# A change to a kernel

A Trainium2 kernel in raw Bass. Each change is traced through the code before it is run; then its result is given, and at the end why.

## The inputs

From the reference program:

~~~python
D_MODEL = 1024
BATCH = 1
SEQ = 512
DEPTH = 1
HEAD_DIM = 64
HEADS_PER_GROUP = 4
DILATED_GROUPS = ((128, 1), (512, 4), (2048, 16))
N_GROUPS = len(DILATED_GROUPS)
N_ATTN_HEADS = N_GROUPS * HEADS_PER_GROUP
ATTN_WIDTH = N_ATTN_HEADS * HEAD_DIM
ATTN_OUT_WIDTH = HEADS_PER_GROUP * HEAD_DIM
ROT_DIM = HEAD_DIM // 4
ROPE_THETA = 500000.0
BLOCK = 128
POOL_WINDOWS = (2, 4, 8, 16)
POOL_GROUP_WIDTH = 128
POOL_WIDTH = len(POOL_WINDOWS) * POOL_GROUP_WIDTH
N_BRANCHES = 2
IN_WIDTH = 3 * ATTN_WIDTH + POOL_WIDTH + N_BRANCHES * D_MODEL
D_FF = 2816
RMS_EPS = 1e-6
DEPTH_2 = 2
CHUNK = 64
N_MIXERS = 2
N_HEADS = 16
HEAD_DIM_2 = D_MODEL // N_HEADS
IDX_HEADS = 8
IDX_DIM = 64
TOPK_MAX = 256
Q_BLOCK = 128
ROPE_THETA_2 = 10000.0
SSM_GROUP = 16
N_GROUPS_2 = D_MODEL // SSM_GROUP
SSM_STATE = 64
CONV_W = 3
EPS = 1e-6
NEG = -1e30
N_ATTN = (DEPTH_2 + 1) // 2
N_SSM = DEPTH_2 // 2
IN_COLS = 3 * D_MODEL + IDX_HEADS * IDX_DIM + IDX_DIM + IDX_HEADS
def setup_inputs(seed=0):
    out = dict(first_inputs(seed))
    for name, value in second_inputs(seed + 1).items():
        if name != "x":
            out[name + "_2"] = value
    return out
def setup_inputs(seed=0):
    import zlib
    import numpy as np
    out = dict(_drawn_inputs(seed))
    spreads = {}
    factors = {'ffn1_norm': 5.332,
     'mix_norm': 5.013,
     'pool_scale': 5.573,
     'ffn2_norm': 6.749,
     'norm_mix_2': 8.0,
     'norm_ffn_2': 6.393,
     'attn_q_gain_2': 8.0,
     'attn_k_gain_2': 8.0,
     'ssm_a_re_2': 64.0,
     'ssm_a_im_2': 35.64,
     'ssm_log_dt_2': 43.32,
     'ssm_b_re_2': 46.888,
     'ssm_b_im_2': 48.896,
     'ssm_c_re_2': 46.64,
     'ssm_c_im_2': 51.92,
     'ffn_conv_b_2': 6.872}
    for name, (base, spread) in spreads.items():
        noise = np.random.default_rng([zlib.crc32(name.encode()), seed]).standard_normal(out[name].shape)
        drawn = base * np.exp(spread * noise) if base else spread * noise
        out[name] = __import__('jax').numpy.asarray(drawn.astype(out[name].dtype))
    for name, factor in factors.items():
        out[name] = (out[name] * factor).astype(out[name].dtype)
    return out
~~~

## The kernel

This version passes the check below. Parts that the changes do not touch are left out, as marked.

~~~python
from contextlib import ExitStack
import numpy as np
import concourse.bass as bass
from concourse import mybir
F32 = mybir.dt.float32
I32 = mybir.dt.int32
ALU = mybir.AluOpType
ACT = mybir.ActivationFunctionType
AX = mybir.AxisListType
P = 128
T = 512
D = 1024
KC = D // P
F = 2816
FC = F // P
# ... lines 16 to 22 left out
NP = FC // 2
HALF = T // 2
HD = 64
# ... lines 26 to 44 left out
    def add(name, a):
        a = np.asarray(a, np.float32)
        if a.ndim == 1:
            a = a[:, None]
        full = np.zeros((P, a.shape[1]), np.float32)
        full[:a.shape[0]] = a
        start = sum(x.shape[1] for x in parts)
        CONST[name] = (start, start + full.shape[1])
        parts.append(full)
# ... lines 54 to 97 left out
NK = T // STRIDE
# ... lines 99 to 101 left out
VROWS = {}
VTILES = 6
def vector_rows():
    at = 0
# ... lines 106 to 116 left out
def vector_columns(inputs):
    rows = np.zeros((VTILES * P, P), np.float32)
    def put(at, x):
        x = np.asarray(x).reshape(-1, P)
        rows[at:at + x.shape[0]] = x
# ... lines 122 to 127 left out
    for name in ("attn_q_gain_2", "attn_k_gain_2"):
        gain = np.asarray(inputs[name]).reshape(2, HD // 2)
        put(VROWS[name], np.tile(gain, (2, 1)))
        put(VROWS[name + " swapped"], np.tile(gain[::-1], (2, 1)))
    return np.ascontiguousarray(rows.reshape(VTILES, P, P).transpose(2, 0, 1))
def glu_events():
    events = [(1, 0, "P1"), (1, 0, "P5")] + [("plain", p, w) for p in range(2) for w in range(2)]
    events += [(1, 0, name) for name in ("P6", "P7", "P2", "P4", "P3")] + [(1, 1, name) for name in PAIR_ORDER]
    return events + [(b, w, name) for b in (2, 3) for w in range(2) for name in PAIR_ORDER]
# ... lines 137 to 151 stand in the diff
        return events + [("tile", m) for m in range(KC)]
    for q in range(KC // 2):
        events += [("down", q, name) for name in ("P1", "P6", "P7", "P5", "slot0", "slot1", "P2", "P4", "P3")]
    return events
GLU = {name: n + 1 for n, name in enumerate(glu_events())}
EVENTS = [{name: n + 1 for n, name in enumerate(ffn_events(k))} for k in range(4)]
FFN_SLOTS = [FC + (3 * (KC // 2) if k in STRASSEN_DOWN else KC) for k in range(4)]
# ... lines 159 to 167 stand in the diff
G_MIXED0 = running([4 * NP if k in STRASSEN_DOWN else 0 for k in range(4)])
M1_SLOTS, M1_TILES = 3 + 6 + 8 + 2 + 3 + 4, 12 + 7 * 6 + 7 * 8 + 4 + 16 + 7 * 4
# ... lines 170 to 174 left out
SLOT0, TILE0 = {}, {}
# ... lines 176 to 181 left out
NORM_OF_FFN = (0, 2, 5, 7)
STAGES = ("ffn0", "mix1", "ffn1", "mix2", "ffn2", "ssm", "ffn3")
def slot_frees():
    frees = {}
    def put(n, e):
        frees[n] = e
    for k in range(4):
# ... lines 189 to 195 stand in the diff
                    put(n + FC + 3 * q + g, e + EVENTS[k]["down", q, name])
            continue
        n, e = n + FC, e + EVENTS[k]["tile", 0] - 1
# ... lines 199 to 248 left out
def build(nc, a, out, stop=None):
    ctx = ExitStack()
    with ctx:
        def sb(name, shape, dt=F32):
            return ctx.enter_context(nc.sbuf_tensor(name, shape, dt))
# ... lines 254 to 256 left out
        hT = sb("hT", [P, KC, T])
        ring = sb("ring", [P, RING, SLOT])
# ... lines 259 to 262 left out
        poolw = sb("poolw", [P, 4, P])
        acc = sb("acc", [P, T])
        sq = sb("sq", [P, 2, T])
        rs = sb("rs", [P, T])
        norm_small = sb("norm_small", [P, 6 * NB])
# ... lines 268 to 273 stand in the diff
            return const[0:rows, lo:hi]
# ... lines 275 to 294 left out
        hx = phase[:, FC * T:FC * T + 3 * (KC // 2) * HALF].rearrange("p (s c t) -> p s c t", s=3, c=KC // 2)
        quadrants = [act_t[:, 2 * w:2 * w + 2, :].rearrange("p j t -> p (j t)") for w in range(2)]
        convolved = [[sq[:, 0, :], sq[:, 1, :]], [acc[:, :], rs[:, :]]]
        cond_wide = ps[:, 5:7, :].rearrange("p b t -> p (b t)")
# ... lines 299 to 322 stand in the diff
            return phase[:, at + HALF * s:at + HALF * (s + 1)]
# ... lines 324 to 354 left out
        tile_done = sem("tile_done")
# ... lines 356 to 367 left out
        silu_done = sem("silu_done")
# ... lines 369 to 408 left out
        taps = sem("conv_taps")
        base_tap = sem("conv_base")
        combined = sem("weights_combined")
# ... lines 412 to 414 left out
        in_copied = sem("inner_first_products_copied")
        in_mixed = sem("inner_tokens_combined")
        quad = sem("quadrant_steps")
        last_copied = sem("first_quadrants_copied")
# ... lines 419 to 456 left out
        def down_pe(pe, k, after_half=None):
            n0, e0 = SLOT0[f"ffn{k}"], TILE0[f"ffn{k}"]
            norm, p0 = NORM_OF_FFN[k], FC * k
            nd = n0 + FC
            for q in range(4):
                for s in range(2):
                    slot_wait(pe, nd + 2 * q + s)
                    for t in range(2):
                        m = 2 * q + t
# ... lines 466 to 471 stand in the diff
                            if q == 0 and t == 0:
                                pe.wait_ge(gated, p0 + 2 * (f // 2) + 2)
# ... lines 474 to 480 left out
        def up_blocks(n):
            x = ring[:, n % RING, 0:SLOT_W].rearrange("p (j c x) -> p j c x", j=2, c=KC // 2)
            return x[:, 0, :, 0:P], x[:, 1, :, 0:P], x[:, 0, :, P:], x[:, 1, :, P:]
# ... lines 484 to 486 left out
        def mixes(n, chunks):
            x = ring[:, n % RING, SLOT_W:].rearrange("p (s c x) -> p s c x", s=3, c=KC // 2)
            return x[:, 0, 0:chunks], x[:, 1, 0:chunks], x[:, 2, 0:chunks]
# ... lines 490 to 494 left out
        def combine(pool, i, blocks, sums):
# ... lines 496 to 500 left out
            pool.tensor_tensor(a21, a11, a21, ALU.subtract).then_inc(combined, 1)
# ... lines 502 to 511 stand in the diff
            for p in range(NP):
# ... lines 513 to 516 left out
                for w in INNER if p else ():
                    pool.wait_ge(tile_done, e0 + EVENTS[k][("up", p - 1, w, "P3") if p > 1 else ("up", 0, 1, "P1")])
# ... lines 519 to 530 left out
        def h_mix_dve(dve, k):
# ... lines 532 to 534 left out
            t1, t2, t4 = (hx[:, s] for s in range(3))
            dve.wait_ge(h_ready, h0 + KC // 2)
            dve.tensor_tensor(t1, b12, b11, ALU.subtract).then_inc(h_mixed, 1)
            dve.wait_ge(h_ready, h0 + KC)
            dve.wait_ge(h_mixed, i + T1_AT)
            dve.tensor_tensor(t2, b22, t1, ALU.subtract).then_inc(h_mixed, 1)
            dve.tensor_tensor(b12, b22, b12, ALU.subtract).then_inc(h_mixed, 1)
# ... lines 542 to 549 stand in the diff
            if p == 0:
                return QUADS0[k] + Q_FIRST * w + FIRST_STEP[name]
            return quad_pair(k, p, PAIR_STEP[w, name])
        def quad_down(k, q, step):
            return QUADS0[k] + Q_UP + Q_DOWN * q + step
# ... lines 555 to 576 stand in the diff
            right = {"P1": lambda c: hT[:, c, 0:HALF], "P2": lambda c: hT[:, KC // 2 + c, 0:HALF],
                     "P3": lambda c: hT[:, KC // 2 + c, HALF:], "P4": lambda c: hx[:, 2, c],
                     "P5": lambda c: hx[:, 0, c], "P6": lambda c: hx[:, 1, c], "P7": lambda c: hT[:, c, HALF:]}
            bank_of = {"P1": 0, "P2": 0, "P6": 1, "P7": 2, "P4": 2, "P5": 3, "P3": 3}
            def inner(p, w, name):
                b11, b12, b21, b22 = inner_right(w)
                t1, t2, t4 = inner_sums(k, w)[0]
                tokens = {"P1": b11, "P2": b21, "P3": b22, "P4": t4, "P5": t1, "P6": t2, "P7": b12}[name]
# ... lines 585 to 596 stand in the diff
                    mm = pe.matmul(ps[:, inner_bank(w), at:at + P], left[:, c], tokens[:, c],
                                   start=(name == "P1" and c == 0), stop=(c == 1), skip_group_check=True)
                mm.then_inc(tile_done, 1)
            def first_result_read(p, w):
                if k >= 2:
                    pe.wait_ge(last_copied, FC * (k - 2) + 2 * p + w + 1)
                elif w == 0:
                    pe.wait_ge(silu_done, FC * k + 2 * p + 1)
# ... lines 605 to 611 stand in the diff
                        continue
# ... lines 613 to 622 stand in the diff
                        pe.wait_ge(quad, quad_up(k, p, w, "P7" if name == "P4" else "P5"))
                    if p >= 1 and name == "P3":
# ... lines 625 to 638 stand in the diff
                        mm = pe.matmul(ps[:, 4 * w + bank_of[name], 0:HALF], left[:, c], right[name](c),
                                       start=(opens and c == 0), stop=(c == KC // 2 - 1), skip_group_check=True)
                    mm.then_inc(tile_done, 1)
        def strassen_down_pe(pe, k, between=None):
# ... lines 643 to 647 left out
            for q in range(KC // 2):
                bank_of = {name: 4 * (q % 2) + b for name, b in
                           (("P1", 0), ("P2", 0), ("P6", 1), ("P7", 2), ("P4", 2), ("P5", 3), ("P3", 3))}
                for half, names in enumerate((("P1", "P6", "P7", "P5"), ("P2", "P4", "P3"))):
                    for g, (lo, hi) in enumerate(GROUPS):
                        n, last = n0 + 3 * q + g, hi == NP
                        if half == 0:
# ... lines 655 to 664 stand in the diff
                                elif name == "P6":
                                    pe.wait_ge(quad, quad_down(k, q - 2, 1))
# ... lines 667 to 670 left out
                            if name == "P4" and g == 0:
                                pe.wait_ge(quad, quad_down(k, q, 4))
                            if name == "P3" and g == 0:
                                pe.wait_ge(quad, quad_down(k, q, 5))
                            if name in COMBINED_AT:
                                pe.wait_ge(combined, COMBINED0[k] + COMBINED_UP + 4 * (3 * q + g) + COMBINED_AT[name])
# ... lines 677 to 688 left out
        def first_step(dve, k, w, step):
# ... lines 690 to 692 left out
            dve.wait_ge(tile_done, TILE0[f"ffn{k}"] + EVENTS[k]["up", 0, w, name])
# ... lines 694 to 696 left out
            elif step == 2:
                dve.wait_ge(quad, quad_up(k, 0, w, "P6"))
                ins = dve.tensor_tensor(c22, u, ps[:, bank + 2, 0:HALF], ALU.add)
            elif step == 3:
                dve.wait_ge(quad, quad_up(k, 0, w, "P7"))
# ... lines 702 to 705 left out
            ins.then_inc(quad, 1)
        def pair_step(dve, k, p, step):
# ... lines 708 to 714 stand in the diff
                dve.wait_ge(quad, quad_pair(k, p, n))
            def inner(w, lo, hi):
                return ps[:, inner_bank(w), lo * P:hi * P]
# ... lines 718 to 724 stand in the diff
                after(1)
                x = u[:, P:].rearrange("p (s t) -> p s t", s=3)
                add(x, x, v6.unsqueeze(1).to_broadcast([P, 3, P]))
            if step in (3, 4):
# ... lines 729 to 735 stand in the diff
                add(g[1][:, P:], b1, v7)
# ... lines 737 to 755 left out
            if step in (15, 16):
                w = step - 15
# ... lines 758 to 771 stand in the diff
            t1, t2, t4 = (gx(r, s) for s in range(3))
            dve.wait_ge(gated, FC * k + 2 * r + 2)
            dve.tensor_tensor(t1, b12, b11, ALU.subtract).then_inc(g_mixed, 1)
            dve.wait_ge(g_mixed, i + T1_AT)
            dve.tensor_tensor(t2, b22, t1, ALU.subtract).then_inc(g_mixed, 1)
            dve.tensor_tensor(b12, b22, b12, ALU.subtract).then_inc(g_mixed, 1)
# ... lines 778 to 784 stand in the diff
            act.wait_ge(tile_done, TILE0[f"ffn{k}"] + EVENTS[k]["up", p, w, "P5"])
            act.activation(inner_v(k, w), ps[:, inner_bank(w), 0:P], ACT.Copy).then_inc(in_copied, 1)
        def strassen_silu_act(act, k, after=lambda p: None):
            e0, p0 = TILE0[f"ffn{k}"], FC * k
            def first(p, w):
                act.wait_ge(tile_done, e0 + EVENTS[k]["up", p, w, "P1"])
                if p >= 1:
                    act.wait_ge(quad, quad_up(k, p - 1, w, "P3"))
                act.activation(u2[:, w, :], ps[:, 4 * w, 0:HALF], ACT.Copy).then_inc(u_copied, 1)
            def silu(p):
                x = quadrants[0]
                act.wait_ge(tile_done, e0 + EVENTS[k]["up", p, 0, "P2"])
# ... lines 797 to 805 stand in the diff
                if p == 0:
# ... lines 807 to 811 left out
                else:
# ... lines 813 to 819 stand in the diff
                        for n in (2, 3):
                            ada_load(act, k, n + 3)
                silu(p)
                after(p)
                if p == 0:
# ... lines 825 to 831 stand in the diff
            def product(p, part):
                g = gT[:, 4 * p * HALF:4 * (p + 1) * HALF]
                dve.wait_ge(silu_done, p0 + 2 * p + part + 1)
                if part == 0:
# ... lines 836 to 842 stand in the diff
                    for step in range(1, 6):
# ... lines 844 to 851 left out
                    h_inner_dve(dve, k, ("t3",))
                    product(p, 1)
# ... lines 854 to 868 stand in the diff
                after(p)
            g_mix_last_dve(dve, k)
        def strassen_down_act(act, k, after=lambda q: None):
# ... lines 872 to 878 stand in the diff
            e0 = TILE0[f"ffn{k}"]
            u, c22 = u2[:, 0, :], u2[:, 1, :]
            for q in range(KC // 2):
# ... lines 882 to 884 left out
                def done(name):
                    dve.wait_ge(tile_done, e0 + EVENTS[k]["down", q, name])
# ... lines 887 to 896 left out
                dve.tensor_tensor(u, u, ps[:, bank + 1, 0:HALF], ALU.add).then_inc(quad, 1)
                dve.wait_ge(quad, at(1))
                quadrant(two, 0, u).then_inc(quad, 1)
                quadrant(one, 1, u).then_inc(quad, 1)
                slab(1)
                done("P7")
                dve.tensor_tensor(c22, u, ps[:, bank + 2, 0:HALF], ALU.add).then_inc(quad, 1)
# ... lines 904 to 907 left out
                dve.wait_ge(quad, at(4))
                dve.tensor_tensor(c22, c22, ps[:, bank + 3, 0:HALF], ALU.add).then_inc(quad, 1)
                dve.wait_ge(quad, at(5))
                quadrant(two, 1, c22).then_inc(quad, 1)
                slab(3)
                done("P2")
                quadrant(one, 0, ps[:, bank, 0:HALF]).then_inc(quad, 1)
# ... lines 915 to 948 left out
        def residual_dve(dve, n, tile, bank_of, factor, after=None, squares=True):
# ... lines 950 to 1083 left out
        def shift_act(act, n, first, shift, after=None):
# ... lines 1085 to 1099 left out
        def ada_load(act, l, s):
            if s >= SLABS:
                return
            if s >= 3:
                act.wait_ge(ada_step, SLABS * l + s - 2)
            act.dma_start(ada_slab[s % 3], a["ada_w_2"][l, s * P:(s + 1) * P, :]).then_inc(slab_loaded[s % 3], 16)
        def ada_slab_dve(dve, l, s):
            slab, at = ada_slab[s % 3], SLABS * l + s
            dve.wait_ge(slab_loaded[s % 3], 16 * (SLABS // 3 * l + s // 3 + 1))
            if s in (0, 4):
                dve.wait_ge(cond_done, 2 * l + (1 if s == 0 else 2))
            cond = cond_wide if 4 <= s < 4 * NP else cond_row
            dve.tensor_tensor_reduce(slab, slab, cond, 1.0, vcol[:, 1, at:at + 1], ALU.mult, ALU.add,
                                     mod[:, at:at + 1]).then_inc(ada_step, 1)
# ... lines 1114 to 1126 left out
        def out_combine_pool(pool, at, n, q, steps=range(4)):
# ... lines 1128 to 1143 left out
        def out_mix_dve(dve, at, c, b11, b12, b21, b22, t1, t2, t4, steps=range(4)):
# ... lines 1145 to 1203 left out
                def done(n):
                    dve.wait_ge(tile_done, e + 7 * q + n)
# ... lines 1206 to 2000 left out
        def mix2_act(act):
# ... lines 2002 to 2028 left out
            for t in range(17):
                if t >= 1:
# ... lines 2031 to 2034 left out
                    act.activation(rbuf[v % 2][:, :], ps[:, 4 + v % 2, :], ACT.Sqrt, bias=C("eps"),
                                   scale=1.0 / HD).then_inc(s_hroot, 1)
# ... lines 2037 to 2048 left out
            for st in range(NU2 + 3):
# ... lines 2050 to 2065 left out
                if st >= 3 and UNITS2[st - 3][1] == NB - 1:
                    pair = UNITS2[st - 3][0]
# ... lines 2068 to 2199 left out
        def conv_weight(l, tap, half, p):
            row = l * 3 + tap
            at = (row % 2) * 2 * FC + half * FC
            return vcol[:, 2 + row // 2, bass.ds(p + at, 1)] if not isinstance(p, int) else \
                vcol[:, 2 + row // 2, at + p:at + p + 1]
        def conv_bias(l, half, p):
            at = l * 2 * FC + half * FC
            return vcol[:, 5, bass.ds(p + at, 1)] if not isinstance(p, int) else vcol[:, 5, at + p:at + p + 1]
        def strassen_conv_act(act, k):
            e0, p0, l = TILE0[f"ffn{k}"], FC * k, k - 2
            def first(p, w):
                act.wait_ge(tile_done, e0 + EVENTS[k]["up", p, w, "P1"])
                if p >= 1:
                    act.wait_ge(quad, quad_up(k, p - 1, w, "P3"))
                act.activation(u2[:, w, :], ps[:, 4 * w, 0:HALF], ACT.Copy).then_inc(u_copied, 1)
# ... lines 2215 to 2272 stand in the diff
                first_step(dve, k, 0, step)
            first_step(dve, k, 1, 1)
# ... lines 2275 to 2279 left out
            first_step(dve, k, 1, 4)
            h_inner_dve(dve, k, ("t2",))
# ... lines 2282 to 2302 stand in the diff
            row = l * 3 + tap
            at = (row % 2) * 2 * FC + half * FC + f
            return vcol[:, 2 + row // 2, at:at + 1]
        def conv_bias(l, half, f):
            at = l * 2 * FC + half * FC + f
            return vcol[:, 5, at:at + 1]
# ... lines 2309 to 2320 left out
        DECAY, TURNS = 0, 1
# ... lines 2322 to 2420 left out
        def ssm_prepare_dve(dve):
# ... lines 2422 to 2428 left out
            def product(out, x, y):
                tt("T1", x + "R", y + "R", ALU.mult)
                tt("KK", x + "I", y + "I", ALU.mult)
                tt(out + "R", "T1", "KK", ALU.subtract)
                tt("T1", x + "R", y + "I", ALU.mult)
                tt("KK", x + "I", y + "R", ALU.mult)
                tt(out + "I", "T1", "KK", ALU.add)
# ... lines 2436 to 2532 left out
        def ssm_turned_act(act, step):
            act.wait_ge(s_par, step + 1)
            if step == 0:
                for n in range(2):
                    for b in range(2):
                        act.activation(CT[n][:, 4 * b:4 * b + 4, :],
                                       ps[:, 4 + 2 * n + b, :].rearrange("p (c s) -> p c s", c=4), ACT.Copy,
                                       scale=1.0 - 2.0 * n).then_inc(s_parc, 1)
# ... lines 2541 to 2737 left out
            def product(b, w, name):
                n, i = n3 + 2 * b + w, 4 * (2 * (b - 1) + w)
                bank = 4 * w + {"P1": 0, "P2": 0, "P6": 1, "P7": 2, "P4": 2, "P5": 3, "P3": 3}[name]
                if name == "P1":
                    slot_wait(pe, n)
                    if b == 1 and w == 0:
                        pe.wait_ge(s_pre, 4 * SSM_UNITS)
                    elif b == 1:
                        pe.wait_ge(s_glu, 2)
                    elif w == 0:
                        pe.wait_ge(s_sig, SIG0 + 2 * (b - 2) + 1)
                    else:
                        pe.wait_ge(s_glu, GATED0 + 3 * (b - 2) + 1)
                if b == 1 and w == 0 and name in ("P7", "P5"):
                    pe.wait_ge(s_g, SSM_UNITS)
                if b >= 2 and name in ("P6", "P7", "P5"):
                    pe.wait_ge(o_quad, glu_step(b - 1, w, {"P6": 1, "P7": 4, "P5": 5}[name]))
                if name == "P2":
                    pe.wait_ge(o_copied, 8 + 2 * (b - 1) + w + 1)
                if name == "P4":
                    pe.wait_ge(o_quad, glu_step(b, w, 2))
                if name == "P3":
                    pe.wait_ge(o_quad, glu_step(b, w, 3))
                if name in COMBINED_AT:
                    pe.wait_ge(o_combined, 32 + i + COMBINED_AT[name])
                left = left_of(out_blocks(n), mixes(n, KC // 2))[name]
                for c in range(KC // 2):
                    if b == 1 and w == 0 and name in MIXED_OF:
                        pe.wait_ge(o_mixed, 4 * (2 * (KC // 2) + c) + MIXED_OF[name])
                    mm = pe.matmul(ps[:, bank, 0:HALF], left[:, c], glu_right(name, c),
                                   start=(name in ("P1", "P6", "P7", "P5") and c == 0), stop=(c == KC // 2 - 1),
                                   skip_group_check=True)
                mm.then_inc(tile_done, 1)
# ... lines 2771 to 2830 left out
                act.wait_ge(tile_done, e3 + GLU[b, w, "P1"])
# ... lines 2832 to 2836 left out
                act.wait_ge(tile_done, e3 + GLU[b, 0, "P2"])
# ... lines 2838 to 2907 left out
                dve.wait_ge(tile_done, e3 + GLU[b, w, ("P6", "P7", "P5", "P4", "P3")[step - 1]])
# ... lines 2909 to 2941 left out
                dve.wait_ge(tile_done, e3 + GLU[b, 1, "P2"])
# ... lines 2943 to 3220 left out
~~~

## The check

Each version is built for the chip and then run in the instruction-level simulator with its race detector on. The run must end, and the outputs must be finite and agree with the reference within bounds. A version can fail by a data race, a semaphore race, a deadlock, NaN or inf, wrong values, a read of memory that it has not written, or a refusal by the build. The simulator fills memory that was never written with NaN and refuses most reads of bytes that still belong to an earlier tile.

## Change 1, to the kernel above

~~~diff
--- before.py
+++ after.py
@@ -137,15 +137,16 @@
 STRASSEN_DOWN = (0, 1, 3)
 PAIR_ORDER = ("P1", "P6", "P7", "P5", "P2", "P4", "P3")
 GROUPS = ((0, 4), (4, 8), (8, 11))
-INNER = (2, 3)
+INNER = (2, 3, 4)
 def pair_steps(p):
     if p == 0:
         order = [(w, name) for name in ("P1", "P2") for w in range(2)]
         return order + [(w, name) for w in range(2) for name in ("P6", "P7", "P5", "P4", "P3")]
-    order = [(0, "P1"), (1, "P1")] + [(w, name) for w in INNER for name in ("P1", "P6", "P7", "P5")]
-    order += [(0, "P5"), (0, "P2")] + [(2, name) for name in ("P2", "P4", "P3")] + [(1, "P5")]
-    order += [(3, name) for name in ("P2", "P4", "P3")]
-    return order + [(1, "P2"), (0, "P4"), (0, "P3"), (1, "P4"), (1, "P3")]
+    opening, closing = ("P1", "P6", "P7", "P5"), ("P2", "P4", "P3")
+    order = [(0, "P1"), (1, "P1")] + [(w, name) for w in (2, 3) for name in opening]
+    order += [(0, "P5"), (0, "P2")] + [(2, name) for name in closing] + [(1, "P5"), (1, "P2")]
+    order += [(3, name) for name in closing] + [(4, name) for name in opening]
+    return order + [(0, "P3"), (1, "P3")] + [(4, name) for name in closing]
 def ffn_events(k):
     events = [("up", p, w, name) for p in range(NP) for w, name in pair_steps(p)]
     if k not in STRASSEN_DOWN:
@@ -159,9 +160,9 @@
 FFN_TILES = [len(EVENTS[k]) for k in range(4)]
 def running(counts):
     return [sum(counts[:k]) for k in range(len(counts))]
-Q_FIRST, Q_PAIR, Q_DOWN = 5, 20, 7
+Q_FIRST, Q_PAIR, Q_DOWN = 5, 25, 7
 Q_UP = 2 * Q_FIRST + (NP - 1) * Q_PAIR
-COMBINED_UP = 4 * FC + 8 * (NP - 1)
+COMBINED_UP = 4 * FC + 12 * (NP - 1)
 COPIES0 = running([FC + (KC // 2 if k in STRASSEN_DOWN else 0) for k in range(4)])
 QUADS0 = running([Q_UP + (KC // 2 * Q_DOWN if k in STRASSEN_DOWN else 0) for k in range(4)])
 COMBINED0 = running([COMBINED_UP + (12 * (KC // 2) if k in STRASSEN_DOWN else 0) for k in range(4)])
@@ -189,7 +190,7 @@
         n, e = SLOT0[f"ffn{k}"], TILE0[f"ffn{k}"]
         for b in range(FC // 2):
             for w in range(2):
-                put(n + 2 * b + w, e + EVENTS[k]["up", b, w, "P3"])
+                put(n + 2 * b + w, e + EVENTS[k]["up", b, 4 if b else w, "P3"])
         if k in STRASSEN_DOWN:
             for q in range(KC // 2):
                 for g, name in enumerate(("slot0", "slot1", "P3")):
@@ -268,6 +269,7 @@
         gains2 = sb("gains2", [P, KC])
         act_t = sb("act_t", [P, 4, T])
         phase = sb("phase", [P, 24576])
+        extra = sb("extra", [P, 3 * P])
         ps = ctx.enter_context(nc.psum_tensor("ps", [P, 8, T], F32))
         def C(name, rows=P):
             lo, hi = CONST[name]
@@ -299,24 +301,25 @@
         def conv_tile(p, w, i):
             return ps[:, 5 + i, :] if w == 0 and 1 <= p < NP - 1 else convolved[w][i]
         def inner_bank(w):
-            return w - 1
+            return {2: 1, 3: 2, 4: 4}[w]
         masks = const[:, CONST["mask_band0"][0]:CONST["pool_count"][1]]
         RING_TOP = 20480
         def inner_pieces(k):
+            flat = [phase[:, FC * T - 4 * P:FC * T], poolw[:, :, :].rearrange("p g d -> p (g d)"), masks[:, 0:12 * P]]
             if k < 2:
-                flat = [masks[:, 0:12 * P], sq[:, :, :].rearrange("p j t -> p (j t)"), acc[:, :]]
+                flat += [sq[:, :, :].rearrange("p j t -> p (j t)"), acc[:, :], rs[:, :]]
             else:
-                flat = [phase[:, RING_TOP:RING_TOP + 16 * P], masks[:, 0:8 * P]]
+                flat += [phase[:, RING_TOP:RING_TOP + 16 * P]]
             return [x[:, at:at + 2 * P].rearrange("p (c x) -> p c x", c=2) for x in flat
                     for at in range(0, x.shape[1], 2 * P)]
         def inner_sums(k, w):
             x = inner_pieces(k)
-            return x[3 * (w - 2):3 * (w - 2) + 3], x[6 + 3 * (w - 2):6 + 3 * (w - 2) + 3]
+            at = 6 * (w - 2)
+            return x[at:at + 3], x[at + 3:at + 6]
         def inner_v(k, w):
-            x = rs[:, 0:2 * P] if k < 2 else masks[:, 8 * P:10 * P]
-            return x[:, (w - 2) * P:(w - 1) * P]
+            return extra[:, (w - 2) * P:(w - 1) * P]
         def inner_right(w):
-            x = hx[:, 1] if w == 2 else hT[:, 0:KC // 2, HALF:]
+            x = {2: hx[:, 1], 3: hT[:, 0:KC // 2, HALF:], 4: hx[:, 2]}[w]
             return x[:, 0:2, 0:P], x[:, 0:2, P:], x[:, 2:4, 0:P], x[:, 2:4, P:]
         def gx(r, s):
             at = FC * T + 3 * (KC // 2) * HALF + 3 * HALF * r if r < 8 else FC * T + 3 * HALF * (r - 8)
@@ -466,6 +469,7 @@
                         if s == 0 and q >= 2:
                             pe.wait_ge(x_ready, KC * norm + m - 3)
                         if s == 0 and q == 0 and t == 0:
+                            pe.wait_ge(last_copied, FC * (k - 2) + 2 * (NP - 1) + 1)
                             pe.wait_ge(quad, quad_up(k, NP - 1, 0, "P3"))
                         for c in range(FC // 2):
                             f = s * (FC // 2) + c
@@ -502,10 +506,10 @@
             pool.wait_ge(combined, i + 2)
             pool.tensor_tensor(s4, a12, s2, ALU.subtract).then_inc(combined, 1)
         def combined_up(k, p, w, step):
-            return COMBINED0[k] + (8 + 16 * (p - 1) if p else 0) + 4 * w + step
+            return COMBINED0[k] + (8 + 20 * (p - 1) if p else 0) + 4 * w + step
         def inner_left(k, p, w):
             pair = [SLOT0[f"ffn{k}"] + 2 * p + j for j in range(2)]
-            x, y = (mixes(n, KC // 2)[1] if w == 2 else up_blocks(n)[2] for n in pair)
+            x, y = (mixes(n, KC // 2)[1] if w == 2 else up_blocks(n)[w - 1] for n in pair)
             return x[:, 0:2], x[:, 2:4], y[:, 0:2], y[:, 2:4]
         def combine_pool(pool, k):
             n0, e0 = SLOT0[f"ffn{k}"], TILE0[f"ffn{k}"]
@@ -542,8 +546,8 @@
             dve.wait_ge(h_mixed, i + T2_AT)
             dve.tensor_tensor(t4, b21, t2, ALU.subtract).then_inc(h_mixed, 1)
         FIRST_STEP = {"P6": 1, "P7": 2, "P5": 3, "P4": 4, "P3": 5}
-        PAIR_STEP = {(0, "P6"): 9, (1, "P6"): 14, (0, "P7"): 17, (1, "P7"): 19, (0, "P5"): 15, (1, "P5"): 16,
-                     (0, "P4"): 17, (1, "P4"): 19, (0, "P3"): 18, (1, "P3"): 20}
+        PAIR_STEP = {(0, "P6"): 9, (1, "P6"): 14, (0, "P5"): 15, (1, "P5"): 16, (0, "P3"): 22, (1, "P3"): 23,
+                     (0, "P4"): 24, (1, "P4"): 25}
         def quad_pair(k, p, step):
             return QUADS0[k] + 2 * Q_FIRST + Q_PAIR * (p - 1) + step
         def quad_up(k, p, w, name):
@@ -555,22 +559,27 @@
         def h_inner_mix(dve, k, w, name):
             b11, b12, b21, b22 = inner_right(w)
             t1, t2, t4 = inner_sums(k, w)[0]
+            at = 12 * k + (8 if w == 4 else 0)
+            count = 1 if w == 4 else 2
             if name == "t1":
                 dve.wait_ge(h_mixed, 4 * k + 4)
                 dve.tensor_tensor(t1, b12, b11, ALU.subtract).then_inc(in_mixed, 1)
             if name == "t2":
-                dve.wait_ge(in_mixed, 8 * k + 2)
+                dve.wait_ge(in_mixed, at + count)
                 dve.tensor_tensor(t2, b22, t1, ALU.subtract).then_inc(in_mixed, 1)
             if name == "t4":
-                dve.wait_ge(in_mixed, 8 * k + 4)
+                dve.wait_ge(in_mixed, at + 2 * count)
                 dve.tensor_tensor(t4, b21, t2, ALU.subtract).then_inc(in_mixed, 1)
             if name == "t3":
-                dve.wait_ge(tile_done, TILE0[f"ffn{k}"] + EVENTS[k]["up", 0, 1, "P7"])
+                dve.wait_ge(tile_done, TILE0[f"ffn{k}"] + EVENTS[k]["up", 0, 1, "P4" if w == 4 else "P7"])
                 dve.tensor_tensor(b12, b22, b12, ALU.subtract).then_inc(in_mixed, 1)
         def h_inner_dve(dve, k, names):
             for name in names:
-                for w in INNER:
+                for w in (2, 3):
                     h_inner_mix(dve, k, w, name)
+        def h_inner_last_dve(dve, k):
+            for name in ("t1", "t2", "t4", "t3"):
+                h_inner_mix(dve, k, 4, name)
         def strassen_up_pe(pe, k):
             n0, e0 = SLOT0[f"ffn{k}"], TILE0[f"ffn{k}"]
             norm, h0 = NORM_OF_FFN[k], h_before(NORM_OF_FFN[k])
@@ -585,12 +594,17 @@
                 left = left_of(inner_left(k, p, w), inner_sums(k, w)[1])[name]
                 at = {"P1": 0, "P2": 0, "P5": 1, "P3": 1, "P7": 2, "P4": 2, "P6": 3}[name] * P
                 if name == "P1":
-                    pe.wait_ge(quad, quad_up(k, p - 1, w - 2, "P6") if p > 1 else quad_up(k, 0, 0, "P6" if w == 2 else "P4"))
+                    if w == 4:
+                        first_result_read(p, 1)
+                    elif p > 1:
+                        pe.wait_ge(quad, quad_up(k, p - 1, w - 2, "P6"))
+                    else:
+                        pe.wait_ge(quad, quad_up(k, 0, 0, "P6" if w == 2 else "P4"))
                     pe.wait_ge(combined, combined_up(k, p, 1, w))
                     if p == 1:
-                        pe.wait_ge(in_mixed, 8 * k + 8)
+                        pe.wait_ge(in_mixed, 12 * k + (12 if w == 4 else 8))
                 if name == "P2":
-                    pe.wait_ge(quad, quad_pair(k, p, 4 if w == 2 else 8))
+                    pe.wait_ge(quad, quad_pair(k, p, {2: 4, 3: 8, 4: 21}[w]))
                 if name in COMBINED_AT:
                     pe.wait_ge(combined, combined_up(k, p, w, COMBINED_AT[name]))
                 for c in range(2):
@@ -605,7 +619,6 @@
                 else:
                     pe.wait_ge(gated, FC * k + 2 * p + 1)
             for p in range(NP):
-                bank_of["P4"] = 0 if p else 2
                 for w, name in pair_steps(p):
                     if w in INNER:
                         inner(p, w, name)
@@ -613,10 +626,10 @@
                     n = n0 + 2 * p + w
                     if name == "P1":
                         slot_wait(pe, n)
-                        if p > 1:
+                        if p > 1 and w == 1:
                             pe.wait_ge(quad, quad_up(k, p - 1, w, "P4"))
-                        if p == 1:
-                            first_result_read(0, w)
+                        if p == 1 or (p > 1 and w == 0):
+                            first_result_read(p - 1, w)
                     if name == "P2":
                         pe.wait_ge(u_copied, COPIES0[k] + 2 * p + w + 1)
                     if p == 0 and name in ("P4", "P3"):
@@ -625,14 +638,12 @@
                         pe.wait_ge(quad, quad_up(k, p, w, "P5"))
                     if p >= 1 and name == "P5":
                         pe.wait_ge(quad, quad_up(k, p - 1, w, "P3"))
-                    if p >= 1 and name == "P4":
-                        first_result_read(p, w)
                     if name in COMBINED_AT:
                         pe.wait_ge(combined, combined_up(k, p, w, COMBINED_AT[name]))
                     if p == 0 and w == 0 and name in MIXED_OF:
                         pe.wait_ge(h_mixed, 4 * k + MIXED_OF[name])
                     left = left_of(up_blocks(n), mixes(n, KC // 2))[name]
-                    opens = name in ("P1", "P6", "P7", "P5") or (p >= 1 and name == "P4")
+                    opens = name in ("P1", "P6", "P7", "P5")
                     for c in range(KC // 2):
                         if p == 0 and w == 0 and name in ("P1", "P2"):
                             pe.wait_ge(h_ready, h0 + (c if name == "P1" else KC // 2 + c) + 1)
@@ -655,10 +666,15 @@
                             slot_wait(pe, n)
                         for name in names:
                             if half == 0 and g == 0 and q < 2:
-                                if q == 0:
-                                    pe.wait_ge(quad, quad_pair(k, NP - 1, {"P1": 17, "P6": 9, "P7": 14, "P5": 18}[name]))
+                                if q == 0 and name == "P1":
+                                    if k >= 2:
+                                        pe.wait_ge(last_copied, FC * (k - 2) + 2 * (NP - 1) + 1)
+                                    else:
+                                        pe.wait_ge(silu_done, FC * k + 2 * (NP - 1) + 1)
+                                elif q == 0:
+                                    pe.wait_ge(quad, quad_pair(k, NP - 1, {"P6": 9, "P7": 14, "P5": 22}[name]))
                                 else:
-                                    pe.wait_ge(quad, quad_pair(k, NP - 1, 19 if name == "P1" else 20))
+                                    pe.wait_ge(quad, quad_pair(k, NP - 1, 25))
                             if half == 0 and g == 0 and q >= 2:
                                 if name == "P1":
                                     pe.wait_ge(quad, quad_down(k, q - 2, 7))
@@ -708,7 +724,8 @@
             u, halves = u2[:, :, :].rearrange("p w t -> p (w t)"), u2
             a1, b0, b1 = u[:, P:2 * P], u[:, 2 * P:3 * P], u[:, 3 * P:]
             g = [quadrants[w][:, 2 * HALF:3 * HALF] for w in range(2)]
-            v6, v7 = inner_v(k, 2), inner_v(k, 3)
+            v6, v7, v4 = (inner_v(k, w) for w in INNER)
+            copies = 3 * ((NP - 1) * k + p - 1)
             def done(w, name):
                 dve.wait_ge(tile_done, TILE0[f"ffn{k}"] + EVENTS[k]["up", p, w, name])
             def after(n):
@@ -718,7 +735,7 @@
             def add(dst, x, y):
                 dve.tensor_tensor(dst, x, y, ALU.add).then_inc(quad, 1)
             if step == 1:
-                dve.wait_ge(in_copied, 2 * ((NP - 1) * k + p - 1) + 1)
+                dve.wait_ge(in_copied, copies + 1)
                 add(v6, v6, inner(2, 3, 4))
             if step == 2:
                 dve.wait_ge(u_copied, COPIES0[k] + 2 * p + 2)
@@ -729,7 +746,7 @@
                 after(step - 1)
                 add(b1, b1, inner(2, 2, 3) if step == 3 else inner(2, 1, 2))
             if step == 5:
-                dve.wait_ge(in_copied, 2 * ((NP - 1) * k + p - 1) + 2)
+                dve.wait_ge(in_copied, copies + 2)
                 add(v7, v7, inner(3, 3, 4))
             if step == 6:
                 after(5)
@@ -758,14 +775,27 @@
                 done(w, "P5")
                 after(13 if w == 0 else 14)
                 add(quadrants[w][:, 3 * HALF:], g[w], ps[:, 4 * w + 3, 0:HALF])
-            if step in (17, 19):
-                w = (step - 17) // 2
-                done(w, "P4")
-                add(g[w], g[w], ps[:, 4 * w, 0:HALF])
-            if step in (18, 20):
-                w = (step - 18) // 2
+            if step == 17:
+                dve.wait_ge(in_copied, copies + 3)
+                add(v4, v4, inner(4, 3, 4))
+            if step == 18:
+                after(17)
+                add(g[0][:, P:], g[0][:, P:], v4)
+            if step == 19:
+                x = g[1].rearrange("p (s t) -> p s t", s=2)
+                add(x, x, v4.unsqueeze(1).to_broadcast([P, 2, P]))
+            if step in (20, 21):
+                after(step - 1)
+                add(g[1][:, P:], g[1][:, P:], inner(4, 2, 3) if step == 20 else inner(4, 1, 2))
+            if step in (22, 23):
+                w = step - 22
                 done(w, "P3")
                 add(quadrants[w][:, HALF:2 * HALF], halves[:, w, :], ps[:, 4 * w + 3, 0:HALF])
+            if step == 24:
+                done(4, "P3")
+                add(g[0], g[0], inner(4, 0, 2))
+            if step == 25:
+                add(g[1][:, 0:P], g[1][:, 0:P], inner(4, 2, 3))
         def g_mix_dve(dve, k, r):
             i = G_MIXED0[k] + 4 * r
             b11, b12, b21, b22 = (gT[:, (4 * r + j) * HALF:(4 * r + j + 1) * HALF] for j in range(4))
@@ -778,7 +808,7 @@
             dve.wait_ge(g_mixed, i + T2_AT)
             dve.tensor_tensor(t4, b21, t2, ALU.subtract).then_inc(g_mixed, 1)
         def g_mix_last_dve(dve, k):
-            dve.wait_ge(tile_done, TILE0[f"ffn{k}"] + EVENTS[k]["up", NP - 1, 1, "P4"])
+            dve.wait_ge(tile_done, TILE0[f"ffn{k}"] + EVENTS[k]["up", NP - 1, 4, "P3"])
             for r in range(8, NP):
                 g_mix_dve(dve, k, r)
         def inner_copy_act(act, k, p, w):
@@ -797,9 +827,12 @@
                 if p >= 1:
                     act.wait_ge(gated, p0 + 2 * (p - 1) + 1)
                 act.activation(x[:, 0:HALF], ps[:, 0, 0:HALF], ACT.Silu).then_inc(silu_done, 1)
-                for n in range(1 if p == 0 else 3):
+                for n in range(1 if p == 0 else 2):
                     ada_load(act, k, 4 * p + n + 3)
-                act.wait_ge(quad, quad_up(k, p, 0, "P3"))
+                if p >= 1:
+                    inner_copy_act(act, k, p, 4)
+                    ada_load(act, k, 4 * p + 2 + 3)
+                act.wait_ge(quad, quad_up(k, p, 0, "P4" if p else "P3"))
                 act.activation(x[:, HALF:], x[:, HALF:], ACT.Silu).then_inc(silu_done, 1)
             for p in range(NP):
                 first(p, 0)
@@ -813,7 +846,7 @@
                     if p > 1:
                         ada_load(act, k, 4 * (p - 1) + 3 + 3)
                     first(p, 1)
-                    for w in INNER:
+                    for w in (2, 3):
                         inner_copy_act(act, k, p, w)
                     if p == 1:
                         cond_wide_act(act, k)
@@ -825,7 +858,7 @@
                     ada_load(act, k, 1 + 3)
             ada_load(act, k, 4 * NP - 1 + 3)
             ada_load(act, k, 4 * NP - 1 + 4)
-        SLAB_BEHIND = (8, 9, 16)
+        SLAB_BEHIND = (8, 9, 21, 25)
         def strassen_silu_dve(dve, k, after=lambda p: None):
             p0 = FC * k
             x, y = quadrants
@@ -836,7 +869,7 @@
                     dve.wait_ge(tile_done, TILE0[f"ffn{k}"] + EVENTS[k]["up", p, 1, "P2"])
                     dve.tensor_tensor(g[:, 0:HALF], x[:, 0:HALF], ps[:, 4, 0:HALF], ALU.mult).then_inc(gated, 1)
                 else:
-                    dve.wait_ge(quad, quad_up(k, p, 1, "P3"))
+                    dve.wait_ge(quad, quad_up(k, p, 1, "P4" if p else "P3"))
                     dve.tensor_tensor(g[:, HALF:], x[:, HALF:], y[:, HALF:], ALU.mult).then_inc(gated, 1)
             for p in range(NP):
                 if p == 0:
@@ -854,15 +887,14 @@
                     for n in (2, 3):
                         ada_slab_dve(dve, k, n)
                 else:
-                    for step in range(1, 17):
+                    for step in range(1, 26):
                         pair_step(dve, k, p, step)
+                        if step == 11:
+                            product(p, 0)
                         if step in SLAB_BEHIND:
                             ada_slab_dve(dve, k, 4 * p + SLAB_BEHIND.index(step))
-                    product(p, 0)
-                    pair_step(dve, k, p, 17)
-                    ada_slab_dve(dve, k, 4 * p + 3)
-                    for step in range(18, 21):
-                        pair_step(dve, k, p, step)
+                        if step == 8 and p == 1:
+                            h_inner_last_dve(dve, k)
                     product(p, 1)
                 if p < 8:
                     g_mix_dve(dve, k, p)
@@ -872,7 +904,7 @@
             e0 = TILE0[f"ffn{k}"]
             for q in range(KC // 2):
                 act.wait_ge(tile_done, e0 + EVENTS[k]["down", q, "P1"])
-                act.wait_ge(quad, quad_down(k, q - 1, 4) if q else quad_up(k, NP - 1, 1, "P3"))
+                act.wait_ge(quad, quad_down(k, q - 1, 4) if q else quad_up(k, NP - 1, 1, "P4"))
                 act.activation(u2[:, 0, :], ps[:, 4 * (q % 2), 0:HALF], ACT.Copy).then_inc(u_copied, 1)
                 after(q)
         def strassen_residual_dve(dve, k, factor, add=None):
@@ -2215,58 +2247,63 @@
             def last(p, w):
                 act.wait_ge(tile_done, e0 + EVENTS[k]["up", p, w, "P2"])
                 if p >= 1:
-                    act.wait_ge(taps, TAPS * l + 8 * (p - 1) + 4 * w + 4)
+                    act.wait_ge(taps, TAPS * l + 8 * (p - 1) + 2 * tap_place(p - 1, w, 0) + 2)
                 act.activation(quadrants[w][:, 0:HALF], ps[:, 4 * w, 0:HALF], ACT.Copy).then_inc(last_copied, 1)
-            def base(p, w):
+            def base(p, w, i):
                 if p >= 1:
                     act.wait_ge(gated, p0 + 2 * p)
-                for i in (1, 0):
-                    act.wait_ge(quad, quad_up(k, p, w, "P4" if i else "P3"))
-                    if i == 0:
-                        act.wait_ge(last_copied, FC * l + 2 * p + w + 1)
-                    act.activation(conv_tile(p, w, i), quadrants[w][:, i * T:(i + 1) * T], ACT.Identity,
-                                   bias=conv_bias(l, w, 2 * p + i), scale=conv_weight(l, 2, w, 2 * p + i))\
-                        .then_inc(base_tap, 1)
+                act.wait_ge(quad, quad_up(k, p, w, "P4" if i else "P3"))
+                if i == 0:
+                    act.wait_ge(last_copied, FC * l + 2 * p + w + 1)
+                act.activation(conv_tile(p, w, i), quadrants[w][:, i * T:(i + 1) * T], ACT.Identity,
+                               bias=conv_bias(l, w, 2 * p + i), scale=conv_weight(l, 2, w, 2 * p + i))\
+                    .then_inc(base_tap, 1)
             def silu(p, i):
-                act.wait_ge(taps, TAPS * l + 8 * p + (6 if i else 8))
+                act.wait_ge(taps, TAPS * l + 8 * p + 2 * tap_place(p, 1, i) + 2)
                 act.activation(convolved[1][i], convolved[1][i], ACT.Silu).then_inc(silu_done, 1)
             for p in range(NP):
                 first(p, 0)
+                early = 1 if p <= 1 else 0
                 if p >= 1:
-                    silu(p - 1, 1)
+                    silu(p - 1, early)
                 first(p, 1)
                 if p >= 1:
-                    silu(p - 1, 0)
-                    for w in INNER:
+                    silu(p - 1, 1 - early)
+                    for w in (2, 3):
                         inner_copy_act(act, k, p, w)
                 last(p, 0)
                 if p == 0:
-                    base(p, 0)
+                    base(p, 0, 1)
+                    base(p, 0, 0)
                 last(p, 1)
-                if p >= 1:
-                    base(p, 0)
-                base(p, 1)
+                if p == 0:
+                    base(p, 1, 1)
+                    base(p, 1, 0)
+                else:
+                    inner_copy_act(act, k, p, 4)
+                    for i in range(2):
+                        for w in range(2):
+                            base(p, w, i)
+            silu(NP - 1, 0)
             silu(NP - 1, 1)
-            silu(NP - 1, 0)
         TAPS = 8 * NP
+        def tap_place(p, w, i):
+            return 2 * w + 1 - i if p == 0 else w + 2 * i
         def strassen_conv_dve(dve, k):
             p0, l = FC * k, k - 2
             def tile_taps(p, w, i):
-                j = 1 - i
-                at = TAPS * l + 8 * p + 4 * w + 2 * j
+                j = tap_place(p, w, i)
+                at = TAPS * l + 8 * p + 2 * j
                 c, t = quadrants[w][:, i * T:(i + 1) * T], conv_tile(p, w, i)
-                dve.wait_ge(base_tap, 2 * FC * l + 4 * p + 2 * w + j + 1)
+                dve.wait_ge(base_tap, 2 * FC * l + 4 * p + j + 1)
                 dve.scalar_tensor_tensor(t[:, 1:], c[:, 0:T - 1], conv_weight(l, 1, w, 2 * p + i), t[:, 1:],
                                          ALU.mult, ALU.add).then_inc(taps, 1)
                 dve.wait_ge(taps, at + 1)
                 dve.scalar_tensor_tensor(t[:, 2:], c[:, 0:T - 2], conv_weight(l, 0, w, 2 * p + i), t[:, 2:],
                                          ALU.mult, ALU.add).then_inc(taps, 1)
-            def earlier(p, w):
-                tile_taps(p, w, 1)
-                tile_taps(p, w, 0)
             def product(p, i):
-                dve.wait_ge(taps, TAPS * l + 8 * p + 4)
-                dve.wait_ge(silu_done, p0 + 2 * p + (1 if i else 2))
+                dve.wait_ge(taps, TAPS * l + 8 * p + 2 * tap_place(p, 0, i) + 2)
+                dve.wait_ge(silu_done, p0 + 2 * p + (1 if (i == 1) == (p == 0) else 2))
                 dve.tensor_tensor(gT[:, (2 * p + i) * T:(2 * p + i + 1) * T], conv_tile(p, 0, i), convolved[1][i],
                                   ALU.mult).then_inc(gated, 1)
             for step in range(1, 6):
@@ -2282,21 +2319,32 @@
             first_step(dve, k, 1, 5)
             h_inner_dve(dve, k, ("t4", "t3"))
             for p in range(1, NP):
-                earlier(p - 1, 1)
-                product(p - 1, 1)
-                product(p - 1, 0)
+                if p == 1:
+                    tile_taps(0, 1, 1)
+                    tile_taps(0, 1, 0)
+                    product(0, 1)
+                    product(0, 0)
+                else:
+                    for w in range(2):
+                        tile_taps(p - 1, w, 1)
+                    product(p - 1, 0)
+                    product(p - 1, 1)
                 for step in range(1, 9):
                     pair_step(dve, k, p, step)
+                if p == 1:
+                    h_inner_last_dve(dve, k)
                 if k in STRASSEN_DOWN and p - 1 < 8:
                     g_mix_dve(dve, k, p - 1)
-                for step in range(9, 19):
+                for step in range(9, 23):
                     pair_step(dve, k, p, step)
-                earlier(p, 0)
-                pair_step(dve, k, p, 19)
-                pair_step(dve, k, p, 20)
-            earlier(NP - 1, 1)
+                tile_taps(p, 0, 0)
+                for step in range(23, 26):
+                    pair_step(dve, k, p, step)
+                tile_taps(p, 1, 0)
+            for w in range(2):
+                tile_taps(NP - 1, w, 1)
+            product(NP - 1, 0)
             product(NP - 1, 1)
-            product(NP - 1, 0)
             if k in STRASSEN_DOWN:
                 g_mix_last_dve(dve, k)
         def conv_weight(l, tap, half, f):
~~~

### Trace

1. Hunks in order.
 - `INNER` gains 4; `pair_steps(p>=1)` drops outer P4 and moves (1,P2), (0,P3), (1,P3).
 - `Q_PAIR` 25, `COMBINED_UP` with 12; slots free at (b,4,P3).
 - `extra` [P,384] added; `inner_bank(4)` = bank 4; scratch pieces remapped over the gT tail, `poolw`, `masks`, and sq/acc/rs or phase.
 - `down_pe`: extra `last_copied` wait. `combined_up` stride 20; `inner_left` takes a22 for w=4.
 - `PAIR_STEP` renumbered; `h_inner_mix` counts 12 per k; new `h_inner_last_dve`.
 - PE waits for P1, P2, P4 and the down banks; DVE steps 17-25; ACT copy for w=4; ada slabs and products moved.
 - Convolution taps, base, silu and product reordered.

2. Counts. `pair_steps(1)`: outer P1, P5, P2, P3 twice is 8, plus 3*7 inner is 29 distinct events. `combined`: p=0 gives 8, each later p gives 4*5=20, so 8+200=208; `4*22+12*10`=208. `quad`: steps 1 to 25 each increment once. `in_copied`: ACT copies w=2, 3, 4, and `copies = 3 * ((NP - 1) * k + p - 1)` matches. Closed.

3. Does the inner algebra replace P4? Left is a22 split over two slots, right is `hx[:, 2]` = t4, so the product is P4. Step 17 makes U=P1+P6 (column 3). Step 18 adds U to the upper right block, 19 to both lower blocks, 20 adds P7 and 21 adds P5 to the lower right. After P2, P4, P3 accumulate, columns 0, 1, 2 hold P1+P2, P5+P3, P7+P4; step 24 adds 0 and 1 to g[0], step 25 adds 2 to g[1]'s left block. Every quadrant is complete. Only P1's first matmul has start=True, so later columns find clear bits in bank 4 and overwrite, then accumulate, as the Trainium skill's PSUM page states.

4. Does adding U and P4 to g spoil the last quadrant, which is g+P5? Steps 15 and 16 read g first, and step 18 does `after(17)`, so quad shows both complete. Steps 19 to 21 wait along the chain. Step 24 rereads g[0], written at 18, and the waits in 20 and 21 cover it; step 25 rereads g[1]'s left block from 19, also covered. Closed.

5. Bank 4. At p=5, (1,P1) waits `quad_up(4,1,"P4")`, step 25. (1,P2) follows `u_copied`. Inner P1 calls `first_result_read(p, 1)`: for k<2 that is gated 2p+1, the product reading `ps[:, 4]`; for k>=2 it is last_copied 2p+2. ACT's v4 copy waits inner P5; step 17 waits that copy; inner P2 waits quad 21. No reader and PE writer overlap. At p=1, (1,P1) waits `first_result_read(0, 1)`. Bank 0 for p>1 waits silu_done or last_copied of p-1, its last reader. Bank 3 waits 15 before P3 and the previous 22 before P5; bank 7 waits 16 and 23.

6. Can k<2 deadlock, with PE inner 4 needing product(p,0) at step 11? That product needs the first silu and (1,P2); (1,P2) precedes inner 3 closing on PE, which of the quad steps waits only step 8. ACT reaches silu after copies 2 and 3. Steps up to 14 can need at most inner 3's P3, which also precedes inner 4. Closed.

7. Slabs. ACT loads 4p+3 and 4p+4 need slabs 4p and 4p+1, done behind steps 8 and 9. Then copy 4, then load 4p+5 needs slab 4p+2, behind step 21, which needs copy 4, already issued. Load 4p+6 in the next trip needs slab 4p+3, behind 25, whose data was loaded before copy 4. No cycle.

8. Slab 43 now reads `cond_wide` (banks 5, 6) after step 25, while down q=1 waits only quad 25. Can PE write bank 5 during that read? Down q=0 runs group (8,11) before q=1 and needs `g_mixed` for r=10, which needs `product(10,1)` and so follows slab 43 on DVE, a strict FIFO. The deciding `g_mixed` wait lies in lines left out, but q=0 P6 cannot read t2 for r=10 without it. Closed on that condition.

9. Second silu waits step 24, which includes 22; product(p,1) waits step 25, which includes 23. The down copy into u2 waits 25, after both halves were read. For k=3, banks 0 to 3 wait last_copied, 9, 14, 22. `down_pe` covers the same with last_copied and 22.

10. Convolution, p=0: places (0,1),(0,0),(1,1),(1,0) are 0..3, matching base order. For p>=1, `w + 2 * i` gives (0,0),(1,0),(0,1),(1,1), matching ACT's loop and the DVE tap order. ACT waits 22, 23, 24, 25 in turn; DVE's `tile_taps(p, 0, 0)` sits after 22, so neither waits for a later event. `last(p,0)` waits taps 8(p-1)+2, and `last(p,1)` +4; from p-1=0 these are 4 and 8. Silu order at p=1 is i=1 then 0, later 0 then 1, matching product's `(i == 1) == (p == 0)`. The last trip uses 0 then 1. Closed.

11. `h_inner_last_dve`: `in_mixed` 12k+9..12; t2 waits 12k+9, t4 waits 12k+10, PE waits 12k+12. It overwrites hx[:,2]'s b12 after the (0,1,P4) tile, the last outer P4. It runs after step 8 of p=1; PE meets it only at inner 4. No cycle.

12. Scratch. There are 18 pieces: gT tail 2, poolw 2, masks 6, then 8. gT tail [10752,11264) is written only by the last product, after step 24 waited (10,4,P3). For k>=2, phase 20480..22528 is just above gx, which ends at 14336+8*768=20480. sq/acc/rs serve as convolution tiles there and are not inner pieces.

13. For k<2, Pool writes s pieces 16 and 17 into `rs` after tile (0,1,P1), which implies only h_ready 4. Could the norm still read rs for chunks 4..7? Pool needs slot (1,1) loaded. If `RING` is 3, that load needs slot (0,0) freed at (0,0,P3), which follows all eight chunks. `RING` is in lines left out, and so are the norm's rs reads. This stays a possible race.

14. `poolw` becomes scratch in ffn0, before mix1. Masks were already scratch in ffn0, so their load must come later; poolw's load line is left out. Pieces 2 and 3 belong to w=2, whose P3 precedes w=3's P4, the last masks reader, so a load joined to the masks' load would still be ordered. Unproved.

15. `extra` adds 1536 bytes per partition; the total cannot be formed. In-place a21 writes inside a22 touch nothing read later, since outer P4 is gone, and both slots are held until (b,4,P3).

16. Every printed chain closes: algebra, bank 4, counters, slabs, taps. The riskiest new access is Pool's write of `rs` at p=1, ordered only if slot (1,1)'s load waits for slot (0,0); next is poolw in ffn0. The bank 4 reuse is closed by `first_result_read(p, 1)`. A pass is forecast, with a data race as the main alternative.

Verdict before the run: it passes the check (chance of passing: 69 in 100).

### Result

The version passed the check. It also gave the right result on a Trainium2 chip.

## Why change 1 passed

A near version failed with a data race:

~~~text
RaceCondition: Single-core race (core 0)
WRITE(ring) without proper synchronization with prior op READ(ring) which is Pool instruction #33, but this WRITE is only synchronized with Pool instructions through #32. The current op is SDMA packets on HWDGE queue of SP (qSPDynamicHW) engines 0,1,2,3,4,5,6,7,8,9,10,11,12,13,14,15 (#12 on engine 0).
Prior Instruction I-19165 :  PL TensorTensor wait:S[weights_combined]>=26 out=[dt.float32@rs_set+256:[[512, 128], [1, 256]]] in=[dt.float32@ring_set+8832:[[14336, 128], [256, 2], [1, 128]], dt.float32@rs_set:[[512, 128], [1, 256]]] op=AluOpType.subtract  update:S[weights_combined]++1
[cut]
~~~

From that version to this one:

~~~diff
--- before.py
+++ after.py
@@ -191,5 +191,5 @@
         for b in range(FC // 2):
             for w in range(2):
-                put(n + 2 * b + w, e + EVENTS[k]["up", b, w, "P3"])
+                put(n + 2 * b + w, e + EVENTS[k]["up", b, 4 if b else w, "P3"])
         if k in STRASSEN_DOWN:
             for q in range(KC // 2):
~~~

The easiest break was the ring slot's release. `inner_left` now hands product 4 `up_blocks(n)[w - 1]`, the a22 blocks of both slots of a pair. `pair_steps` puts `(0, "P3"), (1, "P3")` before product 4's closing P2, P4, P3. So an outer P3 no longer means that Pool and PE have finished with the slot. `EVENTS[k]["up", b, 4 if b else w, "P3"]` keeps it right: the last product's P3 follows its P4 and consumes Pool's last sum.

The near version differs only there, releasing at `(b, w, "P3")`. Its message names Pool's subtract waiting for `weights_combined` 26. For k=0, p=1, w=4 the base is 8 + 4*4 = 24, so the wait `i + 2` is 26: this is the `s4` step. Its output, `rs`+256, is piece 17, the third s piece of w=4. The SP DMA into `ring` was ordered only after Pool #32, not this read, #33. The outer P3 follows only product 4's opening tiles.

The rule is from the code and message: a slot may be refilled only after an event that implies its last reader. The contents of `COMBINED_AT` are not printed, so P3's wait on `s4` is likely. The near version on a chip: not run.

The trace in hindsight. The forecast was right. Step 15 decided it, in one clause: "both slots are held until (b,4,P3)". Steps 3 to 5 close the sums and bank 4. One detail of step 4 is false: "Steps 19 to 21 wait along the chain". Step 19 has no wait of its own in the diff, only 20 and 21 call `after(step - 1)`; what covers step 19 is the `after(17)` of step 18, issued before it on the same engine.

Step 16 is false: "ordered only if slot (1,1)'s load waits for slot (0,0)". The message gives `ring` 14336 elements per partition; with a slot of 2048 + 1536 = 3584, likely from `up_blocks` and `mixes`, `RING` is 4. The fourth slot then waits for no release, yet the check passed. Step 13 supposed "If `RING` is 3" the same way.

Steps 8, 13 and 14 rested on left-out lines. The pass settles that the checker sees no race on `rs` or `poolw`; what orders them is not printed.

To carry over. When a change adds a product that reads a ring slot after the tile that used to release it, move the release to an event that implies the last read by every engine, including the Pool sums built from that slot.
